# A change to a kernel

A Trainium2 kernel in raw Bass for eight cores. Each change is traced through the code before it is run; then its result is given, and at the end why.

## The inputs

From the reference program:

~~~python
D_MODEL = 1024
BATCH = 16
SEQ = 2048
DEPTH = 4
N_MIXERS = 3
D_FF = 4 * D_MODEL
N_GROUPS = 4
GROUP_DIM = D_MODEL // N_GROUPS
POOL_WINDOWS = (2, 4, 8, 16)
CONV_WIDTH = 31
CONV_PAD = CONV_WIDTH // 2
D_CONV = D_MODEL
NORM_EPS = 1e-6
LN_EPS = 1e-5
RES_SCALE = (2 * DEPTH) ** -0.5
kernel_name = 'hybrid_pool_conv_fourier_encoder'
def setup_inputs(seed: int = 0) -> dict:
    key = jax.random.key(seed)
    keys = iter(jax.random.split(key, 64))
    f32 = jnp.float32
    def dense(shape, fan_in, scale=1.0):
        return jax.random.normal(next(keys), shape, f32) * (scale * fan_in ** -0.5)
    def gain(n):
        return 1.0 + 0.02 * jax.random.normal(next(keys), (n,), f32)
    def bias(n):
        return 0.02 * jax.random.normal(next(keys), (n,), f32)
    inp = {'x': jax.random.normal(next(keys), (BATCH, SEQ, D_MODEL), f32)}
    def mlp_params(i):
        inp[f'l{i}_norm_mlp'] = gain(D_MODEL)
        inp[f'l{i}_mlp_up'] = dense((D_MODEL, D_FF), D_MODEL)
        inp[f'l{i}_mlp_down'] = dense((D_FF, D_MODEL), D_FF, RES_SCALE)
    def pool_params(i):
        inp[f'l{i}_norm_mix'] = gain(D_MODEL)
        inp[f'l{i}_pool_w_in'] = dense((D_MODEL, D_MODEL), D_MODEL)
        inp[f'l{i}_pool_w_group'] = dense((N_GROUPS, GROUP_DIM, GROUP_DIM), GROUP_DIM)
        inp[f'l{i}_pool_scale'] = gain(D_MODEL)
        inp[f'l{i}_pool_w_out'] = dense((D_MODEL, D_MODEL), D_MODEL, RES_SCALE)
        mlp_params(i)
    def conv_params(i):
        inp[f'l{i}_norm_mix'] = gain(D_MODEL)
        inp[f'l{i}_conv_w_in'] = dense((D_MODEL, 2 * D_CONV), D_MODEL)
        inp[f'l{i}_conv_dw'] = dense((CONV_WIDTH, D_CONV), CONV_WIDTH)
        inp[f'l{i}_conv_dw_bias'] = bias(D_CONV)
        inp[f'l{i}_conv_ln_g'] = gain(D_CONV)
        inp[f'l{i}_conv_ln_b'] = bias(D_CONV)
        inp[f'l{i}_conv_w_out'] = dense((D_CONV, D_MODEL), D_CONV, RES_SCALE)
        mlp_params(i)
    def fourier_params(i):
        inp[f'l{i}_norm_mix'] = gain(D_MODEL)
        inp[f'l{i}_fourier_w_in'] = dense((D_MODEL, D_MODEL), D_MODEL)
        inp[f'l{i}_fourier_w_out'] = dense((D_MODEL, D_MODEL), D_MODEL, RES_SCALE)
        mlp_params(i)
    pool_params(0)
    conv_params(1)
    fourier_params(2)
    pool_params(3)
    inp['final_norm'] = gain(D_MODEL)
    return inp
~~~

## The kernel

This version passes the check below. Parts that the changes do not touch are left out, as marked.

~~~python
import math
import numpy as np
import ml_dtypes
import concourse.bass as bass
import concourse.mybir as mybir
from concourse.bass_utils import run_bass_kernel_spmd
F32 = mybir.dt.float32
BF16 = mybir.dt.bfloat16
AF = mybir.ActivationFunctionType
ALU = mybir.AluOpType
POOL_WINDOWS = (2, 4, 8, 16)
CONV_W = 31
CONV_PAD = 15
NORM_EPS = 1e-6
LN_EPS = 1e-5
TT = 512
GRAN = 256
class Cfg:
    def __init__(self, S=2048, D=1024, FF=4096, NSEQ=2, kinds=("pool", "conv", "four", "pool"),
                 layer_ids=None, final=True, SL=512, arena_bytes=220160, dma_scratch=8192):
        self.S, self.D, self.FF, self.NSEQ = S, D, FF, NSEQ
        self.kinds = tuple(kinds)
        self.layer_ids = tuple(layer_ids) if layer_ids is not None else tuple(range(len(kinds)))
        self.final = final
        self.DC = D // 128
        self.GC = self.DC // 4
        self.DG = D // 4
        self.NT = S // TT
        self.TC = S // 128
        self.SL = SL
        self.arena_bytes = arena_bytes
        self.dma_scratch = dma_scratch
        assert D % 512 == 0 and S % TT == 0 and FF % SL == 0 and self.TC % 2 == 0
def vec_layout(cfg):
    lay, off = {}, 0
    def put(name, n):
        nonlocal off
        lay[name] = off
        off += n
    DC = cfg.DC
    for kind, li in zip(cfg.kinds, cfg.layer_ids):
# ... lines 42 to 52 left out
def weight_names(cfg):
    names = []
    for kind, li in zip(cfg.kinds, cfg.layer_ids):
        if kind == "pool":
            names += [(f"l{li}_pool_w_in", (cfg.D, cfg.D)), (f"l{li}_pool_w_gt", (128, 4 * cfg.GC * cfg.DG)),
                      (f"l{li}_pool_w_out", (cfg.D, cfg.D))]
        elif kind == "conv":
            names += [(f"l{li}_conv_w_in", (cfg.D, 2 * cfg.D)), (f"l{li}_conv_w_out", (cfg.D, cfg.D)),
                      (f"l{li}_conv_wsel", (128, cfg.D // 16 * 40))]
        else:
            names += [(f"l{li}_fourier_w_in_t", (cfg.D, cfg.D)), (f"l{li}_fourier_w_out_perm", (cfg.D, cfg.D)),
                      (f"l{li}_fourier_w_out_x", (128, cfg.D))]
        names += [(f"l{li}_mlp_up", (cfg.D, cfg.FF)), (f"l{li}_mlp_down", (cfg.FF, cfg.D))]
    return names
def pack_vecs(cfg, inputs):
    lay, nv = vec_layout(cfg)
    DC = cfg.DC
    V = np.zeros((128, nv), np.float32)
    def colmajor(v):
        return np.asarray(v, np.float32).reshape(DC, 128).T
    for name, off in lay.items():
# ... lines 74 to 89 left out
def const_tables(cfg):
# ... lines 91 to 96 left out
    DG, GC, S, TC, NT = cfg.DG, cfg.GC, cfg.S, cfg.TC, cfg.NT
# ... lines 98 to 111 left out
    def trig(f, tt_, kk):
        return f(2.0 * np.pi * ((np.outer(tt_, kk) % S).astype(np.float64)) / S)
# ... lines 114 to 119 left out
    def chunks(x):
        return x.reshape(x.shape[0] // 128, 128, x.shape[1]).transpose(1, 0, 2).reshape(128, -1)
# ... lines 122 to 124 left out
class Op:
    __slots__ = ("eng", "build", "deps", "signal", "count", "chan", "group", "seq", "waits", "gend")
class Prog:
    ENG = ("pe", "act", "dve", "pool", "sp")
    def __init__(self):
        self.ops = {e: [] for e in self.ENG}
        self.lastw = {}
        self.readers = {}
        self.chan_ops = {}
        self.gcache = {}
        self.seq = 0
# ... lines 136 to 138 left out
        dims = ap.ap
        key = (ap.tensor.name, ap.offset, dims, str(ap.dtype))
# ... lines 141 to 145 left out
        off = ap.offset % pstep if pstep > 0 else ap.offset
# ... lines 147 to 163 left out
    def add(self, eng, build, reads=(), writes=(), chan=None, group=None):
        op = Op()
        op.eng, op.build, op.chan, op.group, op.signal = eng, build, chan, group, False
        op.seq = self.seq
        self.seq += 1
        deps = {}
        def dep(d):
            if d is None:
                return
            if d.chan is None and d.eng == "pe" and eng == "pe" and chan is None:
                return
            if chan is not None and d.chan == chan and d.group == group:
                return
            key = ("c", d.chan) if d.chan else ("e", d.eng)
            cur = deps.get(key)
            if cur is None or d.seq > cur.seq:
                deps[key] = d
        rg = set()
        for ap in reads:
            rg.update(self.gran(ap))
        wg = set()
        for ap in writes:
            wg.update(self.gran(ap))
        for g in rg:
            dep(self.lastw.get(g))
        for g in wg:
            dep(self.lastw.get(g))
            rd = self.readers.get(g)
            if rd:
                for r in rd.values():
                    dep(r)
        mykey = ("c", chan) if chan else ("e", eng)
        for g in rg:
            if g not in wg:
                self.readers.setdefault(g, {})[mykey] = op
        for g in wg:
            self.lastw[g] = op
            self.readers[g] = {}
        op.deps = list(deps.values())
        for d in op.deps:
            d.signal = True
        self.ops[eng].append(op)
        if chan:
            self.chan_ops.setdefault(chan, []).append(op)
        return op
    def finalize(self):
# ... lines 210 to 225 left out
        for e in self.ENG:
            waited = {}
            for op in self.ops[e]:
                w = []
                for d in op.deps:
                    if d.chan:
                        key, val = ("c", d.chan), d.gend
                    else:
                        key, val = ("e", d.eng), d.count
                    if waited.get(key, 0) < val:
                        waited[key] = val
                        w.append((key, val))
                op.waits = w
    def sem_keys(self):
        keys = [("e", e) for e in self.ENG if any(o.chan is None for o in self.ops[e])]
        keys += [("c", ch) for ch in self.chan_ops]
        return keys
    def emit(self, block, sems, final_waits):
        attr = {"pe": "tensor", "act": "scalar", "dve": "vector", "pool": "gpsimd", "sp": "sync"}
        for e in self.ENG:
            ops = self.ops[e]
            if not ops:
                continue
            def body(eng, ops=ops, e=e):
                for op in ops:
                    for key, val in op.waits:
                        eng.wait_ge(sems[key], val)
                    ins = op.build(eng)
                    if op.chan:
                        ins.then_inc(sems[("c", op.chan)], 16)
                    elif op.signal:
                        ins.then_inc(sems[("e", e)], 1)
                if e == "sp":
                    for key, val in final_waits:
                        eng.wait_ge(sems[key], val)
            getattr(block, attr[e])(body)
def al(x, a=GRAN):
    return (x + a - 1) // a * a
class Rot:
    def __init__(self, items):
        self.items = list(items)
        self.i = 0
    def next(self):
        v = self.items[self.i % len(self.items)]
        self.i += 1
        return v
class Builder:
    def __init__(self, cfg):
        self.cfg = cfg
        self.P = Prog()
        self.nc = bass.Bass("TRN2", target_bir_lowering=False, dynamic_dma_scratch_size=cfg.dma_scratch)
        self.out_final = []
    def mm(self, out, lhsT, rhs, start, stop):
        self.P.add("pe", lambda e: e.matmul(out, lhsT, rhs, start=start, stop=stop),
                   reads=[lhsT, rhs], writes=[out])
    def act(self, out, in_, func, bias=None, scale=None, eng="act"):
        reads = [in_]
        kw = {}
        if bias is not None:
            kw["bias"] = bias
            if not isinstance(bias, (int, float)):
                reads.append(bias)
        if scale is not None:
            kw["scale"] = scale
            if not isinstance(scale, (int, float)):
                reads.append(scale)
        self.P.add(eng, lambda e: e.activation(out, in_, func, **kw), reads=reads, writes=[out])
    def tt(self, out, in0, in1, op, eng="dve"):
        self.P.add(eng, lambda e: e.tensor_tensor(out, in0, in1, op), reads=[in0, in1], writes=[out])
    def ts(self, out, in0, s1, op0, s2=None, op1=None, eng="dve"):
        reads = [in0] + [s for s in (s1, s2) if s is not None and not isinstance(s, (int, float))]
        if op1 is None:
            self.P.add(eng, lambda e: e.tensor_scalar(out, in0, s1, None, op0), reads=reads, writes=[out])
        else:
            self.P.add(eng, lambda e: e.tensor_scalar(out, in0, s1, s2, op0, op1), reads=reads, writes=[out])
    def scan(self, out, in0, in1):
        self.P.add("dve", lambda e: e.tensor_tensor_scan(out, in0, in1, 0.0, ALU.add, ALU.subtract),
                   reads=[in0, in1], writes=[out])
    def stt(self, out, in0, scalar, in1, op0, op1, eng="dve"):
        reads = [in0, in1] + ([] if isinstance(scalar, (int, float)) else [scalar])
        self.P.add(eng, lambda e: e.scalar_tensor_tensor(out, in0, scalar, in1, op0, op1),
                   reads=reads, writes=[out])
    def copy(self, out, in_, eng="dve"):
        if eng == "act":
            self.act(out, in_, AF.Copy)
        else:
            self.P.add(eng, lambda e: e.tensor_copy(out, in_), reads=[in_], writes=[out])
    def recip(self, out, in_):
        self.P.add("dve", lambda e: e.reciprocal(out, in_), reads=[in_], writes=[out])
    def memset(self, ap, val, eng="dve"):
        self.P.add(eng, lambda e: e.memset(ap, val), writes=[ap])
    def dma(self, q, chan, group, out, in_, **kw):
        return self.P.add(q, lambda e: e.dma_start(out=out, in_=in_, **kw), reads=[in_], writes=[out],
                          chan=chan, group=group)
    def view(self, off, dtype, dims):
        esz = 2 if dtype == BF16 else 4
        n = 1
        for d in dims:
            n *= d
        nb = n * esz
        assert off % 4 == 0 and nb % 4 == 0, (off, nb)
        assert off + nb <= self.cfg.arena_bytes, ("arena overflow", off, nb, self.cfg.arena_bytes)
        ap = self.arena[:, off // 4:(off + nb) // 4]
        if dtype != F32:
            ap = ap.bitcast(dtype)
        if len(dims) == 2:
            ap = ap.rearrange("p (a b) -> p a b", a=dims[0])
        elif len(dims) == 3:
            ap = ap.rearrange("p (a b c) -> p a b c", a=dims[0], b=dims[1])
        return ap
    def slab_plan(self):
        cfg = self.cfg
        D, DC, FF, SL = cfg.D, cfg.DC, cfg.FF, cfg.SL
        W = self.wdram
        plan = []
        ns = FF // SL
        assert ns == 8 and 2 * DC * 128 * 8 == self.W_SLOT
        def rows(ap):
            return ap.rearrange("(kc p) n -> p kc n", p=128)
        p = 0
        for q in range(cfg.NSEQ):
            for kind, li in zip(cfg.kinds, cfg.layer_ids):
                if kind == "pool":
                    win, wo = W[f"l{li}_pool_w_in"], W[f"l{li}_pool_w_out"]
                    plan.append(((q, li, "in"), p, [(0, (DC, D), rows(win))]))
                    plan.append(((q, li, "out"), 1 - p, [(0, (DC, D), rows(wo))]))
                elif kind == "conv":
                    win, wo = W[f"l{li}_conv_w_in"], W[f"l{li}_conv_w_out"]
                    hw = D // 2
                    for h in range(2):
                        plan.append(((q, li, "in", h), (p, 1 - p)[h],
                                     [(0, (DC, hw), rows(win[:, h * hw:(h + 1) * hw])),
                                      (DC * hw * 2, (DC, hw), rows(win[:, D + h * hw:D + (h + 1) * hw]))]))
                    plan.append(((q, li, "out"), p, [(0, (DC, D), rows(wo))]))
                else:
                    win, wo = W[f"l{li}_fourier_w_in_t"], W[f"l{li}_fourier_w_out_perm"]
                    plan.append(((q, li, "in"), p, [(0, (DC, D), rows(win))]))
                    plan.append(((q, li, "out"), 1 - p, [(0, (DC, D), rows(wo))]))
                if kind != "pool":
                    p = 1 - p
                up, dn = W[f"l{li}_mlp_up"], W[f"l{li}_mlp_down"]
                for s in (0, 1, 2, 3, 6, 4, 7, 5):
                    slot = s - 4 if s >= 6 else (p + s) % 2
                    plan.append(((q, li, s), slot,
                                 [(0, (DC, SL), rows(up[:, s * SL:(s + 1) * SL])),
                                  (DC * SL * 2, (SL // 128, D), rows(dn[s * SL:(s + 1) * SL, :]))]))
        self.w_free = [True] * 4
        self.w_map = {}
        return plan
    def w_issue(self):
        while self.w_issued < len(self.plan) and self.w_free[self.plan[self.w_issued][1]]:
            key, slot, pieces = self.plan[self.w_issued]
            self.w_free[slot] = False
            views = []
            for (off, dims, src) in pieces:
                dst = self.view(self.W_SLOTS[slot] + off, BF16, dims)
                views.append(dst)
                if self.w_issued == 0 and self.cfg.kinds[0] == "pool":
                    q = dims[1] // 4
                    for g in range(3, -1, -1):
                        self.dma("pool", f"wf{g}", key, dst[:, :, g * q:(g + 1) * q], src[:, :, g * q:(g + 1) * q])
                elif self.w_issued == 1:
                    self.P.add("pool", lambda e, dst=dst, src=src: e.dma_start(out=dst, in_=src),
                               reads=[src, self.X[:, :, 2 * TT:3 * TT]], writes=[dst], chan=f"w{slot}", group=key)
                else:
                    self.dma("pool", f"w{slot}", key, dst, src)
            self.w_map[key] = (slot, views)
            self.w_issued += 1
    def w_get(self, *key):
        self.w_issue()
        return self.w_map[(self.seq_i,) + key][1]
    def w_release(self, *key):
        slot, _v = self.w_map[(self.seq_i,) + key]
        self.w_free[slot] = True
        self.w_issue()
    def vcol(self, name, c, n=1):
        o = self.vlay[name] + c
        return self.VEC[:, o:o + n]
    class NormState:
        def __init__(self, gname, final=False, seq=0, late=False):
            self.gname, self.final, self.seq, self.late = gname, final, seq, late
            self.pending = None
            self.deferred = []
            self.done = set()
            self.after = None
            self.loadq = []
    def emit_pre(self, n, j):
        sl = slice(j * TT, (j + 1) * TT)
        for c in range(self.cfg.DC):
            if n.late:
                self.act(self.H[:, c, sl], self.X[:, c, sl], AF.Copy, scale=self.vcol(n.gname, c))
                self.act(self.SQT[:, c, :], self.X[:, c, sl], AF.Square)
            else:
                self.act(self.H[:, c, sl], self.X[:, c, sl], AF.Square)
        n.pending = j
    def flush_stats(self, n):
        cfg = self.cfg
        j = n.pending
        if j is None:
            return
        n.pending = None
        if n.final and n.loadq:
            self._ready(n.after, n.loadq.pop(0), False)
        sl = slice(j * TT, (j + 1) * TT)
        bank = self.rotS.next()
        for c in range(cfg.DC):
            sq = self.SQT[:, c, :] if n.late else self.H[:, c, sl]
            self.mm(bank, self.ONES, sq, c == 0, c == cfg.DC - 1)
        r = self.RT[j] if n.late else self.RS.next()
        self.act(r, bank, AF.Ln, bias=self.vcol("eps", 0), scale=1.0 / cfg.D)
        self.act(r, r, AF.Exp, scale=-0.5)
        if n.late:
            n.done.add(j)
            return
        def scale(c):
            dst = self.O[j][:, c, :] if n.final else self.H[:, c, sl]
            self.stt(dst, self.X[:, c, sl], self.vcol(n.gname, c), r, ALU.mult, ALU.mult)
            if c < cfg.DC - 1:
                return
            if n.final:
                self.out_final.append(self.dma("sp", f"out{j // 3}", ("o", n.seq, j),
                                               self.outT[n.seq][:, sl].rearrange("(c p) t -> p c t", p=128),
                                               self.O[j]))
                if n.after is not None:
                    self.load_x_tile(n.seq + 1, j)
                    n.loadq.append(j)
            n.done.add(j)
        self.dveq += [(scale, c) for c in range(cfg.DC)]
    def dve_pop(self, k=None):
        while self.dveq and k != 0:
            f, c = self.dveq.pop(0)
            f(c)
            k = None if k is None else k - 1
    def flush_post(self, n):
        self.flush_stats(n)
        self.dve_pop()
    def flush_now(self):
        self.flush_post(self.cur)
    def load_x_tile(self, s, j):
        sl = slice(j * TT, (j + 1) * TT)
        self.dma("sp", f"xin{j}", ("x", s, j), self.X[:, :, sl],
                 self.xT[s][:, sl].rearrange("(c p) t -> p c t", p=128))
    def _ready(self, n, j, drain=True):
        if n is None:
            return
        if self.h_free:
            self.flush_stats(n)
            if drain:
                self.dve_pop()
            self.emit_pre(n, j)
        else:
            n.deferred.append(j)
    def x_ready(self, j):
        self._ready(self.nxt, j)
    def drain(self, n):
        if n is None:
            return
        assert self.h_free
        while n.deferred:
            self.flush_post(n)
            self.emit_pre(n, n.deferred.pop(0))
    def need_H(self, j):
        n = self.cur
        while j not in n.done:
            assert self.h_free
            if self.dveq:
                self.dve_pop()
            elif n.pending is not None:
                self.flush_post(n)
            elif n.deferred:
                self.emit_pre(n, n.deferred.pop(0))
            else:
                raise AssertionError(("H tile never produced", j))
    def rms_stats_sq(self, j):
        raise NotImplementedError
    def proj_residual(self, wout, src_of_kc, j, nk):
        cfg = self.cfg
        sl = slice(j * TT, (j + 1) * TT)
        for oc in range(cfg.DC):
            bank = self.rotA.next()
            for kc in range(nk):
                self.mm(bank, wout[:, kc, oc * 128:(oc + 1) * 128], src_of_kc(kc), kc == 0, kc == nk - 1)
            self.tt(self.X[:, oc, sl], self.X[:, oc, sl], bank, ALU.add)
        self.x_ready(j)
    def mlp(self, li, order):
        cfg = self.cfg
        DC, SL, NT = cfg.DC, cfg.SL, cfg.NT
        FCS = SL // 128
        nslab = cfg.FF // SL
        assert nslab >= 2
        flex = self.FLEX
        A = [self.view(flex + i * FCS * TT * 2, BF16, (FCS, TT)) for i in range(2)]
# ... lines 518 to 520 left out
        last = nslab - 2
# ... lines 522 to 537 left out
        def down(i):
            s, j = steps[i]
            wd = self.w_get(li, s)[1]
            sl = slice(j * TT, (j + 1) * TT)
            a = A[i % 2]
            for dc in range(DC):
                bank = self.rotD.next()
                for fc in range(FCS):
                    self.mm(bank, wd[:, fc, dc * 128:(dc + 1) * 128], a[:, fc, :], fc == 0, fc == FCS - 1)
                self.tt(self.X[:, dc, sl], self.X[:, dc, sl], bank, ALU.add)
                self.dve_pop(1)
                if s == last and dc == 3 and self.nxt is not None:
                    self.flush_stats(self.nxt)
            if s == nslab - 1:
                self.x_ready(j)
            if (s, j) == steps[i] and (i + 1 == len(steps) or all(t[0] != s for t in steps[i + 1:])):
                self.w_release(li, s)
        up(0)
        for i in range(len(steps)):
# ... lines 557 to 559 left out
    def pool_layer(self, li):
        cfg = self.cfg
        DC, GC, DG, S, NT = cfg.DC, cfg.GC, cfg.DG, cfg.S, cfg.NT
        PL = 16
        L = PL + S + 8
        off = self.FLEX
        NU = 4
        Ub = []
        for _i in range(NU):
            Ub.append(self.view(off, F32, (L,))); off += L * 4
        assert off >= self.RT_OFF + NT * TT * 4 + DC * TT * 2
        Pm = self.view(off, BF16, (DC, S)); off += DC * S * 2
        off = self.FLEX_END - L * 4 - DC * DG * 2
        T = self.view(off, F32, (L,))
        WGT = self.view(off, F32, (DC, DG)); off += L * 4
        WGS = self.view(off, BF16, (DC, DG)); off += DC * DG * 2
        assert off <= self.FLEX_END and self.FLEX + DC * S * 2 + NU * L * 4 <= self.FLEX_END - L * 4 - DC * DG * 2
        (win,) = self.w_get(li, "in")
        (wout,) = self.w_get(li, "out")
        self.dma("sp", "wgt", (li, self.seq_i), WGT, self.wdram[f"l{li}_pool_w_gt"])
        for kc in range(DC):
            self.act(WGS[:, kc, :], WGT[:, kc, :], AF.Copy, scale=self.vcol(f"l{li}_pool_scale", kc))
        eo = self.vlay["edges"]
        chunks = [g * GC + oc for g in range(3, -1, -1) for oc in range(GC)]
        for u in Ub:
            self.memset(u[:, 0:PL], 0.0)
            self.memset(u[:, PL + S:L], 0.0)
        def stageA(i, tiles):
            ci = chunks[i]
            u = Ub[i % NU]
            for j in tiles:
                self.need_H(j)
                bank = self.rotA.next()
                for kc in range(DC):
                    self.mm(bank, win[:, kc, ci * 128:(ci + 1) * 128], self.H[:, kc, j * TT:(j + 1) * TT],
                            kc == 0, kc == DC - 1)
                self.act(u[:, PL + j * TT:PL + (j + 1) * TT], bank, AF.Copy)
        def stageB(i):
            ci = chunks[i]
            g = ci // GC
            w = POOL_WINDOWS[g]
            half = w // 2
            u = Ub[i % NU]
            if w >= 8:
                n = S + half - 1
                self.scan(T[:, 0:n], u[:, PL:PL + n], u[:, PL - 2 * half:PL - 2 * half + n])
                tw = T[:, half - 1:half - 1 + S]
            else:
                b0 = PL - half
                n = S + w - 2
                self.tt(T[:, 0:n], u[:, b0:b0 + n], u[:, b0 + 1:b0 + 1 + n], ALU.add)
                if w == 4:
                    self.tt(T[:, 0:S], T[:, 0:S], T[:, 2:2 + S], ALU.add)
                tw = T[:, 0:S]
            ee = tw.rearrange("p (a b) -> p a b", b=half)[:, 0:S // half:S // half - 1, :]
            el = self.VEC[:, eo + g * 16:eo + g * 16 + w].rearrange("p (a b) -> p a b", a=2)
            self.tt(ee, ee, el, ALU.mult)
            self.stt(Pm[:, ci, :], tw, 1.0 / w, u[:, PL:PL + S], ALU.mult, ALU.subtract)
        def compose(g):
            bs = []
            for mc in range(GC):
                for nh in range(2):
                    bank = self.rotA.next()
                    for kd in range(GC):
                        self.mm(bank, WGS[:, g * GC + kd, mc * 128:(mc + 1) * 128],
                                wout[:, g * GC + kd, nh * 512:(nh + 1) * 512], kd == 0, kd == GC - 1)
                    bs.append((mc, nh, bank))
            for mc, nh, bank in bs:
                self.act(wout[:, g * GC + mc, nh * 512:(nh + 1) * 512], bank, AF.Copy)
        first = self.seq_i == 0 and li == cfg.layer_ids[0]
        for j in range(NT - 1):
            if j == NT - 2 and not first:
                self.flush_now()
            for i in range(NU):
                stageA(i, [j])
        for g in range(4):
            compose(g)
        for i in range(DC):
            stageA(i, [NT - 1] if i < NU else range(NT))
            stageB(i)
        self.w_release(li, "in")
        ebanks = [self.rotA.next() for _ in range(6)]
        for n, ci in enumerate(chunks):
            for oc in range(6):
                self.mm(ebanks[oc], wout[:, ci, oc * 128:(oc + 1) * 128], Pm[:, ci, 0:TT], n == 0, n == DC - 1)
        for j in range(NT):
            sl = slice(j * TT, (j + 1) * TT)
            for oc in range(DC):
                if j == 0 and oc < 6:
# ... lines 649 to 656 left out
    def conv_layer(self, li):
        cfg = self.cfg
        DC, S, NT, D = cfg.DC, cfg.S, cfg.NT, cfg.D
        P8, NQ = 8, 5
        NG, TAU = D // 16, S // P8
        VW = TAU + 4
# ... lines 663 to 666 left out
        VP = self.view(vp0, BF16, (NG, VW))
        CP = self.view(base, F32, (NG, TAU))
        r2 = al(vp0 + NG * VW * 2)
        off = r2
        VS = []
        for _i in range(2):
            VS.append(self.view(off, BF16, (P8, TAU))); off += S * 2
        SG = Rot([self.view(off + i * TT * 4, F32, (TT,)) for i in range(2)]); off += 2 * TT * 4
        WSEL = self.view(off, BF16, (NG * NQ, P8)); off += NG * NQ * P8 * 2
        TW = []
        for _i in range(3):
            TW.append(self.view(off, BF16, (2 * NQ, 16, P8))); off += 2 * NQ * 128 * 2
        SQP = []
# ... lines 680 to 682 left out
        off = r2
        ST = self.view(off, BF16, (DC, P8, TAU)); off += DC * S * 2
# ... lines 685 to 687 left out
        MEAN = self.view(off, F32, (TAU,)); off += TAU * 4
        RSTD = self.view(off, F32, (TAU,)); off += TAU * 4
        MSQ = self.RS.next()[:, 0:TAU]
# ... lines 691 to 713 left out
        def spread(c):
            for g in range(8):
                self.dma("sp", f"vp{c % 2}", (li, self.seq_i, c), VP[:, c * 8 + g, 2:2 + TAU],
                         VS[c % 2][16 * g:16 * g + 16, :, :])
# ... lines 718 to 730 left out
        (wout,) = self.w_get(li, "out")
        def build(i):
            self.tt(TW[i % 3], self.MASK.rearrange("p (a b) -> p a b", a=16).unsqueeze(1)
                    .broadcast_to([128, 2 * NQ, 16, P8]),
                    WSEL[:, i * 2 * NQ:(i + 1) * 2 * NQ, :].unsqueeze(2).broadcast_to([128, 2 * NQ, 16, P8]),
                    ALU.mult)
        sbank = self.rotS.next()
        def stats(i):
            sq = SQP[i % 3]
            for h in range(2):
                self.mm(sbank, self.RONE, sq[:, h, :, :], i == 0 and h == 0, i == NG // 2 - 1 and h == 1)
        build(0)
        build(1)
        for i in range(NG // 2):
            bank = self.rotA.next()
            T = TW[i % 3]
# ... lines 747 to 765 left out
        self.act(RSTD, RSTD, AF.Exp, scale=-0.5)
# ... lines 767 to 799 left out
    def four_layer(self, li):
        cfg = self.cfg
        DC, GC, DG, S, NT, D = cfg.DC, cfg.GC, cfg.DG, cfg.S, cfg.NT, cfg.D
        assert GC == 2 and DG == 256 and S == 2048 and D == 1024
        NCOL = DG + 2
        off = self.FLEX
        WAB = self.view(off, BF16, (DC, 4, NCOL))
        QT = self.view(off, BF16, (4, 1026)); off = al(off + DC * 4 * NCOL * 2)
        AB = self.view(off, BF16, (17, 512)); off += 17 * 512 * 2
        A9 = self.view(off, BF16, (9, 128)); off = al(off + 9 * 128 * 2)
        PT = self.view(off, BF16, (5, 1026))
        HEb = [self.view(off + i * 2052, BF16, (1026,)) for i in range(2)]
        HOb = [self.view(off + 4104 + i * 2052, BF16, (1026,)) for i in range(2)]
        off = al(off + 5 * 1026 * 2)
        TB = self.view(off, BF16, (5 * 514 + 12 * 512,))
        CE = TB[:, 0:5 * 514].rearrange("p (a b) -> p a b", a=5)
        CO, SE, SO = [TB[:, 5 * 514 + i * 2048:5 * 514 + (i + 1) * 2048].rearrange("p (a b) -> p a b", a=4)
                      for i in range(3)]
        off = al(off + (5 * 514 + 12 * 512) * 2)
        W9 = self.view(off, BF16, (D,)); off += D * 2
        HX = self.view(off, BF16, (DC, 128)); off += DC * 128 * 2
# ... lines 821 to 824 left out
        (wout,) = self.w_get(li, "out")
        WS = wt
# ... lines 827 to 829 left out
        n = 0
        def evac(out, in_, scale=None):
            nonlocal n
            if n % 2 == 0:
                if scale is None:
                    self.copy(out, in_, eng="act")
                else:
                    self.act(out, in_, AF.Copy, scale=scale)
            elif scale is None:
                self.copy(out, in_, eng="dve")
            else:
                self.ts(out, in_, scale, ALU.mult)
            n += 1
        def compose(dc):
            for g in range(4):
                bank = self.rotS.next()
                for kc in range(GC):
                    self.mm(bank[:, 0:NCOL], wt[:, g * GC + kc, dc * 128:(dc + 1) * 128], self.CSC[:, kc, :],
                            kc == 0, kc == GC - 1)
                self.copy(WAB[:, dc, g, :], bank[:, 0:NCOL], eng="act")
# ... lines 850 to 864 left out
        def folds(kc):
            h = Hf[kc]
            he, ho, hc = HEb[kc % 2], HOb[kc % 2], Hc[kc]
            self.tt(he[:, 1:1024], h[:, 1:1024], h[:, 2047:1024:-1], ALU.add)
            self.tt(ho[:, 1:1024], h[:, 1:1024], h[:, 2047:1024:-1], ALU.subtract)
            self.tt(hc[:, 0, 1:512], he[:, 1:512], he[:, 1023:512:-1], ALU.add)
            self.tt(hc[:, 1, 1:512], he[:, 1:512], he[:, 1023:512:-1], ALU.subtract)
            self.tt(hc[:, 2, 1:512], ho[:, 1:512], ho[:, 1023:512:-1], ALU.subtract)
            self.tt(hc[:, 3, 1:512], ho[:, 1:512], ho[:, 1023:512:-1], ALU.add)
        def lhs(u, kc):
            if u == 16:
                return HX[:, kc, :]
            return Hc[kc][:, u // 4, (u % 4) * 128:(u % 4 + 1) * 128]
        def rhs(u, kc):
            o = 0 if (u < 8 or u == 16) else 128
            return WAB[:, kc, :, o:o + 128]
        first = [0, 4, 8, 12, 1, 5]
        banks = [self.rotA.next() for _ in first]
        for kc in range(DC):
# ... lines 884 to 904 left out
        scale = 1.0 / math.sqrt(S)
        UE, UO, VE, VO = (0, 1, 2, 3, 16), (4, 5, 6, 7), (8, 9, 10, 11), (12, 13, 14, 15)
        def ce_l(g, i):
            return AB[:, UE[i], g * 128:(g + 1) * 128] if g < 4 else A9[:, i, :]
        def co_l(g, i):
            return AB[:, UO[i], g * 128:(g + 1) * 128] if g < 4 else A9[:, 5 + i, :]
# ... lines 911 to 938 left out
        def we(g, oc):
            return WS[:, g, oc * 128:(oc + 1) * 128] if g < 4 else W9[:, oc * 128:(oc + 1) * 128]
# ... lines 941 to 968 left out
        self.w_release(li, "in")
        self.h_free = True
        self.drain(self.nxt)
    def finish(self, s):
        cfg = self.cfg
        if not cfg.final:
            self.out_final.append(self.dma("sp", "out0", ("o", s), self.outT[s].rearrange("(c p) t -> p c t", p=128),
                                           self.X))
            return
        for j in range(cfg.NT):
            self.need_H(j)
        n = self.cur
        while n.loadq:
            self._ready(n.after, n.loadq.pop(0))
    def build(self):
        cfg = self.cfg
        nc = self.nc
        DC, S, D = cfg.DC, cfg.S, cfg.D
        lay, nv = vec_layout(cfg)
        self.vlay = lay
        xT = nc.dram_tensor("xT", [cfg.NSEQ, D, S], F32, kind="ExternalInput").ap()
        vecs = nc.dram_tensor("vecs", [128, nv], F32, kind="ExternalInput").ap()
        cmat = nc.dram_tensor("cmat", [128, 384], BF16, kind="ExternalInput").ap()
        has_four = "four" in cfg.kinds
        if has_four:
            dftc = nc.dram_tensor("dftc", [128, cfg.GC, cfg.DG + 2], BF16, kind="ExternalInput").ap()
            self.dtab = nc.dram_tensor("dtab", [128, 5 * 514 + 12 * 512], BF16, kind="ExternalInput").ap()
        self.wdram = {}
        for name, shape in weight_names(cfg):
            self.wdram[name] = nc.dram_tensor(name, list(shape), F32, kind="ExternalInput").ap()
        self.outT = nc.dram_tensor("outT", [cfg.NSEQ, D, S], F32, kind="ExternalOutput").ap()
        off = 0
        self.X_OFF = off; off += DC * S * 4
        self.H_OFF = off; off += DC * S * 2
        nvb = (nv * 4 + 3) // 4 * 4
        small = nvb + 384 * 2 + (cfg.GC * (cfg.DG + 2) * 2 if has_four else 0) + 2 * TT * 4
        self.W_SLOT = max(DC * cfg.SL * 2 + (cfg.SL // 128) * D * 2, DC * D * 2)
        self.W_SLOT = (self.W_SLOT + 255) // 256 * 256
# ... lines 1007 to 1012 left out
        with nc.allow_low_precision("bf16 matmul operands, fp32 accumulation"), \
                nc.sbuf_tensor("arena", [128, cfg.arena_bytes // 4], F32) as arena, \
                nc.psum_tensor("ps", [128, 8, TT], F32) as ps:
            self.arena = arena
            def flexview(off_, dtype, dims):
                return real_view(off_, dtype, dims)
            so = self.SM_OFF
            self.VEC = self.view(so, F32, (nv,)); so += nvb
            CM = self.view(so, BF16, (384,)); so += 768
# ... lines 1022 to 1039 left out
            if has_four:
                self.dma("sp", "c0", "c", self.CSC, dftc)
            self.h_free = True
            self.RT_OFF = self.FLEX + 14336
            self.RT = [self.view(self.RT_OFF + i * TT * 4, F32, (TT,)) for i in range(cfg.NT)]
            self.SQT = self.view(self.RT_OFF + cfg.NT * TT * 4, BF16, (DC, TT))
            ooff = self.RT_OFF + cfg.NT * TT * 4 + DC * TT * 2
            self.W_SLOTS = [self.W_OFF, self.W_OFF + self.W_SLOT, ooff, ooff + self.W_SLOT]
            ooff += 2 * self.W_SLOT
            self.O = [self.view(o, F32, (DC, TT)) for o in (ooff, ooff, ooff, self.W_SLOTS[2])]
            assert ooff + DC * TT * 4 <= self.FLEX_END, (ooff, self.FLEX, self.FLEX_END, nv, self.SM_OFF)
            self.plan = self.slab_plan()
            self.w_issued = 0
            self.xT = xT
            NS = Builder.NormState
            norms = []
            for s in range(cfg.NSEQ):
                row = []
                for kind, li in zip(cfg.kinds, cfg.layer_ids):
                    row.append(NS(f"l{li}_norm_mix", seq=s))
                    row.append(NS(f"l{li}_norm_mlp", seq=s, late=True))
                if cfg.final:
                    row.append(NS("final_norm", final=True, seq=s))
                else:
                    row.append(None)
                norms.append(row)
            if cfg.final:
                for s in range(cfg.NSEQ - 1):
                    norms[s][-1].after = norms[s + 1][0]
            self.cur = self.nxt = None
            for s in range(cfg.NSEQ):
                self.seq_i = s
                row = norms[s]
                if s == 0 or not cfg.final:
                    for j in range(cfg.NT):
                        self.load_x_tile(s, j)
                        self._ready(row[0], j)
                k = 0
                for kind, li in zip(cfg.kinds, cfg.layer_ids):
# ... lines 1079 to 1092 left out
            P = self.P
# ... lines 1094 to 1100 left out
            with contextlib.ExitStack() as es:
                sems = {}
                for k in keys:
                    sems[k] = es.enter_context(nc.semaphore(f"s_{k[0]}_{k[1]}"))
# ... lines 1105 to 1107 left out
_KINDS = ("pool", "conv", "four", "pool")
def make_in_maps(cfg, inputs, x_shards):
# ... lines 1110 to 1121 left out
    for kind, li in zip(cfg.kinds, cfg.layer_ids):
# ... lines 1123 to 1140 left out
        DG = cfg.DG
# ... lines 1142 to 1151 left out
    for xs in x_shards:
# ... lines 1153 to 1156 left out
def kernel(**inputs):
    x = np.asarray(inputs["x"], np.float32)
    B, S, D = x.shape
    ncores = 8
    nseq = B // ncores
    cfg = Cfg(S=S, D=D, FF=4 * D, NSEQ=nseq, kinds=_KINDS, final=True)
    xT = np.ascontiguousarray(x.transpose(0, 2, 1))
# ... lines 1164 to 1167 left out
    outT = np.concatenate([np.asarray(r["outT"]) for r in res.results], axis=0)
    return np.ascontiguousarray(outT.transpose(0, 2, 1)).astype(np.float32)
~~~

## The check

Each version is built for the chip and then run in the instruction-level simulator with its race detector on. The run must end, and the outputs must be finite and agree with the reference within bounds. A version can fail by a data race, a semaphore race, a deadlock, NaN or inf, wrong values, a read of memory that it has not written, or a refusal by the build. The simulator fills memory that was never written with NaN and refuses most reads of bytes that still belong to an earlier tile. The race detector takes semaphore waits and drains, with what follows from them, as order. Queue order serves between TensorE's matmuls and transposes, except in the row-tile case below; on another engine it does not order a compute instruction's write after an earlier compute instruction's read, whatever the distance. It also counts as data races, when nothing orders them, two engines on one PSUM bank and 32-partition quadrant, reads included; two matmuls from different row tiles of one tiling mode into one bank and quadrant; and two Pool instructions in which different Q7 cores both read or both write the same 16 partitions, the cores being counted from each operand's start partition. A wait on an engine's compute instruction covers its earlier compute instructions. Most reads of SBUF or PSUM bytes last written under another tensor's name are refused, padding included.

## Change 1, to the kernel above

~~~diff
--- before.py
+++ after.py
@@ -335,7 +335,7 @@
         return ap
     def slab_plan(self):
         cfg = self.cfg
-        D, DC, FF, SL = cfg.D, cfg.DC, cfg.FF, cfg.SL
+        D, DC, FF, SL, S = cfg.D, cfg.DC, cfg.FF, cfg.SL, cfg.S
         W = self.wdram
         plan = []
         ns = FF // SL
@@ -348,6 +348,8 @@
                 if kind == "pool":
                     win, wo = W[f"l{li}_pool_w_in"], W[f"l{li}_pool_w_out"]
                     plan.append(((q, li, "in"), p, [(0, (DC, D), rows(win))]))
+                    if q > 0 and li == cfg.layer_ids[0] and cfg.final:
+                        plan.append(((q, li, "x"), 1 - p, [(0, (DC, TT), rows(self.xT[q][:, S - TT:S]))]))
                     plan.append(((q, li, "out"), 1 - p, [(0, (DC, D), rows(wo))]))
                 elif kind == "conv":
                     win, wo = W[f"l{li}_conv_w_in"], W[f"l{li}_conv_w_out"]
@@ -378,7 +380,7 @@
             self.w_free[slot] = False
             views = []
             for (off, dims, src) in pieces:
-                dst = self.view(self.W_SLOTS[slot] + off, BF16, dims)
+                dst = self.view(self.W_SLOTS[slot] + off, F32 if key[2] == "x" else BF16, dims)
                 views.append(dst)
                 if self.w_issued == 0 and self.cfg.kinds[0] == "pool":
                     q = dims[1] // 4
@@ -404,11 +406,13 @@
     class NormState:
         def __init__(self, gname, final=False, seq=0, late=False):
             self.gname, self.final, self.seq, self.late = gname, final, seq, late
-            self.pending = None
+            self.pending = []
+            self.xsrc = {}
+            self.rsrc = None
             self.deferred = []
             self.done = set()
             self.after = None
-            self.loadq = []
+            self.dst = {}
     def emit_pre(self, n, j):
         sl = slice(j * TT, (j + 1) * TT)
         for c in range(self.cfg.DC):
@@ -416,41 +420,69 @@
                 self.act(self.H[:, c, sl], self.X[:, c, sl], AF.Copy, scale=self.vcol(n.gname, c))
                 self.act(self.SQT[:, c, :], self.X[:, c, sl], AF.Square)
             else:
-                self.act(self.H[:, c, sl], self.X[:, c, sl], AF.Square)
-        n.pending = j
+                x = n.xsrc[j][:, c, :] if j in n.xsrc else self.X[:, c, sl]
+                self.act(self.H[:, c, sl], x, AF.Square)
+        n.pending.append(j)
     def flush_stats(self, n):
         cfg = self.cfg
-        j = n.pending
-        if j is None:
+        if not n.pending:
             return
-        n.pending = None
-        if n.final and n.loadq:
-            self._ready(n.after, n.loadq.pop(0), False)
+        j = n.pending.pop(0)
         sl = slice(j * TT, (j + 1) * TT)
         bank = self.rotS.next()
         for c in range(cfg.DC):
             sq = self.SQT[:, c, :] if n.late else self.H[:, c, sl]
             self.mm(bank, self.ONES, sq, c == 0, c == cfg.DC - 1)
-        r = self.RT[j] if n.late else self.RS.next()
+        r = self.RT[j] if n.late or n.rsrc else self.RS.next()
         self.act(r, bank, AF.Ln, bias=self.vcol("eps", 0), scale=1.0 / cfg.D)
         self.act(r, r, AF.Exp, scale=-0.5)
         if n.late:
             n.done.add(j)
             return
+        if n.final:
+            tail = n.after is None and j == cfg.NT - 1
+            o = n.dst[j]
+            for c in range(cfg.DC):
+                self.stt(o[:, c, :], self.X[:, c, sl], self.vcol(n.gname, c), r, ALU.mult, ALU.mult,
+                         eng="dve" if tail else "pool")
+                if tail and c % 2 == 1 or not tail and c == cfg.DC - 1:
+                    c0 = c - 1 if tail else 0
+                    self.out_final.append(self.dma(
+                        "sp", f"out{j}", ("o", n.seq, j),
+                        self.outT[n.seq][c0 * 128:(c + 1) * 128, sl].rearrange("(c p) t -> p c t", p=128),
+                        o[:, c0:c + 1, :]))
+            if n.after is not None:
+                self.load_x_tile(n.seq + 1, j)
+            n.done.add(j)
+            return
         def scale(c):
-            dst = self.O[j][:, c, :] if n.final else self.H[:, c, sl]
-            self.stt(dst, self.X[:, c, sl], self.vcol(n.gname, c), r, ALU.mult, ALU.mult)
-            if c < cfg.DC - 1:
-                return
-            if n.final:
-                self.out_final.append(self.dma("sp", f"out{j // 3}", ("o", n.seq, j),
-                                               self.outT[n.seq][:, sl].rearrange("(c p) t -> p c t", p=128),
-                                               self.O[j]))
-                if n.after is not None:
-                    self.load_x_tile(n.seq + 1, j)
-                    n.loadq.append(j)
-            n.done.add(j)
+            x = n.xsrc[j][:, c, :] if j in n.xsrc else self.X[:, c, sl]
+            self.stt(self.H[:, c, sl], x, self.vcol(n.gname, c), r, ALU.mult, ALU.mult)
+            if c == cfg.DC - 1:
+                n.done.add(j)
         self.dveq += [(scale, c) for c in range(cfg.DC)]
+    def fin_hook(self, six, j, dc):
+        n = self.nxt
+        a = n.after
+        if dc == 3 and six and j >= 1:
+            self.flush_stats(n)
+            if a is not None and j == 2:
+                a.xsrc[2] = n.dst[0]
+                self.dma("sp", "xs", ("xs", n.seq), n.dst[0],
+                         self.xT[n.seq + 1][:, 2 * TT:3 * TT].rearrange("(c p) t -> p c t", p=128))
+        if a is not None:
+            if dc == 7 and six and j >= 2:
+                self.emit_pre(a, j - 2)
+            if dc == 3 and not six and j >= 2:
+                self.flush_stats(a)
+                if j == 3:
+                    self.emit_pre(a, 2)
+        if dc == 7 and not six:
+            if j == 3 and a is not None:
+                a.xsrc[3] = self.w_map[(n.seq + 1, self.cfg.layer_ids[0], "x")][1][0]
+                self.emit_pre(a, 3)
+                n.dst[3] = a.xsrc[3]
+            self.emit_pre(n, j)
     def dve_pop(self, k=None):
         while self.dveq and k != 0:
             f, c = self.dveq.pop(0)
@@ -490,7 +522,7 @@
             assert self.h_free
             if self.dveq:
                 self.dve_pop()
-            elif n.pending is not None:
+            elif n.pending:
                 self.flush_post(n)
             elif n.deferred:
                 self.emit_pre(n, n.deferred.pop(0))
@@ -546,9 +578,12 @@
                     self.mm(bank, wd[:, fc, dc * 128:(dc + 1) * 128], a[:, fc, :], fc == 0, fc == FCS - 1)
                 self.tt(self.X[:, dc, sl], self.X[:, dc, sl], bank, ALU.add)
                 self.dve_pop(1)
-                if s == last and dc == 3 and self.nxt is not None:
+                if self.nxt is not None and self.nxt.final:
+                    if s >= last:
+                        self.fin_hook(s == last, j, dc)
+                elif s == last and dc == 3 and self.nxt is not None:
                     self.flush_stats(self.nxt)
-            if s == nslab - 1:
+            if s == nslab - 1 and not (self.nxt is not None and self.nxt.final):
                 self.x_ready(j)
             if (s, j) == steps[i] and (i + 1 == len(steps) or all(t[0] != s for t in steps[i + 1:])):
                 self.w_release(li, s)
@@ -575,10 +610,7 @@
         WGS = self.view(off, BF16, (DC, DG)); off += DC * DG * 2
         assert off <= self.FLEX_END and self.FLEX + DC * S * 2 + NU * L * 4 <= self.FLEX_END - L * 4 - DC * DG * 2
         (win,) = self.w_get(li, "in")
-        (wout,) = self.w_get(li, "out")
         self.dma("sp", "wgt", (li, self.seq_i), WGT, self.wdram[f"l{li}_pool_w_gt"])
-        for kc in range(DC):
-            self.act(WGS[:, kc, :], WGT[:, kc, :], AF.Copy, scale=self.vcol(f"l{li}_pool_scale", kc))
         eo = self.vlay["edges"]
         chunks = [g * GC + oc for g in range(3, -1, -1) for oc in range(GC)]
         for u in Ub:
@@ -627,16 +659,42 @@
             for mc, nh, bank in bs:
                 self.act(wout[:, g * GC + mc, nh * 512:(nh + 1) * 512], bank, AF.Copy)
         first = self.seq_i == 0 and li == cfg.layer_ids[0]
-        for j in range(NT - 1):
-            if j == NT - 2 and not first:
-                self.flush_now()
-            for i in range(NU):
-                stageA(i, [j])
-        for g in range(4):
+        begun = {}
+        if self.fin is not None:
+            for j in range(NT - 1):
+                for i in range(NU):
+                    stageA(i, [j])
+                if j < 2:
+                    self.flush_stats(self.cur)
+                    self.dve_pop()
+                if j == 1:
+                    self.flush_stats(self.fin)
+                    self.fin = None
+                    self.w_release(li, "x")
+            begun = {i: NT - 1 for i in range(NU)}
+        elif first:
+            for j in range(NT - 1):
+                for i in range(NU):
+                    stageA(i, [j])
+            begun = {i: NT - 1 for i in range(NU)}
+        else:
+            stageA(0, range(NT - 1))
+            stageA(1, range(NT - 1))
+            self.flush_now()
+            stageA(2, range(NT - 1))
+            begun = {i: NT - 1 for i in range(3)}
+        for i in range(DC):
+            stageA(i, range(begun.get(i, 0), NT))
+            if i == 0:
+                for kc in range(DC):
+                    self.act(WGS[:, kc, :], WGT[:, kc, :], AF.Copy, scale=self.vcol(f"l{li}_pool_scale", kc))
+            stageB(i)
+            if i == 5:
+                (wout,) = self.w_get(li, "out")
+            if i == 6:
+                compose(3)
+        for g in (2, 1, 0):
             compose(g)
-        for i in range(DC):
-            stageA(i, [NT - 1] if i < NU else range(NT))
-            stageB(i)
         self.w_release(li, "in")
         ebanks = [self.rotA.next() for _ in range(6)]
         for n, ci in enumerate(chunks):
@@ -975,11 +1033,10 @@
             self.out_final.append(self.dma("sp", "out0", ("o", s), self.outT[s].rearrange("(c p) t -> p c t", p=128),
                                            self.X))
             return
-        for j in range(cfg.NT):
-            self.need_H(j)
-        n = self.cur
-        while n.loadq:
-            self._ready(n.after, n.loadq.pop(0))
+        if self.cur.after is None:
+            self.flush_stats(self.cur)
+        else:
+            self.fin = self.cur
     def build(self):
         cfg = self.cfg
         nc = self.nc
@@ -993,6 +1050,7 @@
         if has_four:
             dftc = nc.dram_tensor("dftc", [128, cfg.GC, cfg.DG + 2], BF16, kind="ExternalInput").ap()
             self.dtab = nc.dram_tensor("dtab", [128, 5 * 514 + 12 * 512], BF16, kind="ExternalInput").ap()
+        self.xT = xT
         self.wdram = {}
         for name, shape in weight_names(cfg):
             self.wdram[name] = nc.dram_tensor(name, list(shape), F32, kind="ExternalInput").ap()
@@ -1046,11 +1104,10 @@
             ooff = self.RT_OFF + cfg.NT * TT * 4 + DC * TT * 2
             self.W_SLOTS = [self.W_OFF, self.W_OFF + self.W_SLOT, ooff, ooff + self.W_SLOT]
             ooff += 2 * self.W_SLOT
-            self.O = [self.view(o, F32, (DC, TT)) for o in (ooff, ooff, ooff, self.W_SLOTS[2])]
+            self.O = [self.view(o, F32, (DC, TT)) for o in (ooff, ooff, self.W_SLOTS[2], self.W_SLOTS[3])]
             assert ooff + DC * TT * 4 <= self.FLEX_END, (ooff, self.FLEX, self.FLEX_END, nv, self.SM_OFF)
             self.plan = self.slab_plan()
             self.w_issued = 0
-            self.xT = xT
             NS = Builder.NormState
             norms = []
             for s in range(cfg.NSEQ):
@@ -1066,6 +1123,10 @@
             if cfg.final:
                 for s in range(cfg.NSEQ - 1):
                     norms[s][-1].after = norms[s + 1][0]
+                    norms[s + 1][0].rsrc = True
+                for s in range(cfg.NSEQ):
+                    norms[s][-1].dst = dict(zip(range(4), self.O))
+            self.fin = None
             self.cur = self.nxt = None
             for s in range(cfg.NSEQ):
                 self.seq_i = s
~~~

### Trace

1. The diff, hunk by hunk:
- `slab_plan`: an "x" entry, slot `1 - p`, before "out" of sequence 1's first pool layer.
- `w_issue`: F32 view for "x".
- `NormState`: `pending` is a list; `xsrc`, `rsrc`, `dst` are new.
- `emit_pre`/`flush_stats`: sources from `xsrc`; `RT[j]` when `rsrc`; the final scale goes to Pool, or to DVE for the tail, with channels `out{j}`.
- `fin_hook`: new, called from `down` for slabs 6 and 7.
- `need_H`: list test.
- `pool_layer`: WGS scaling, `w_get("out")` and compose move later; `fin` branch.
- `finish`: flushes one tile, or stores `self.fin`.
- `build`: `xT` set earlier; `O` becomes ooff, ooff, slot 2, slot 3; `rsrc`, `dst` and `fin` are set.

2. Slots. Pool keeps p, conv and four flip it, so p is 0 again for layer 3 and for sequence 1. In layer 3's MLP the slabs 0,1,2,3,6,4,7,5 take slots 0,1,0,1,2,0,3,1. Sequence 1 then has "in" in slot 0, "x" in slot 1, "out" in slot 1. The "x" piece is 8*512*4 = 16384 B, equal to `W_SLOT`. It can be issued once slab 5 is released. `self.xT` is set before `slab_plan` reads it. The plan index 1 is still (0,0,"out"), so the special branch of `w_issue` is unaffected.

3. Step order in `mlp`. The `steps` list is left out. The printed lines limit it: the old code called `x_ready(j)` after slab 7 and flushed at dc 3 of slab 6. The hook emits tile j at the end of (7,j), flushes one tile per (6,j) with j>=1, and `finish` leaves exactly one tile. That count fits (6,0),(7,0),(6,1),(7,1),...,(6,3),(7,3). If slab 6 ran a tile ahead, (6,3) would flush tile 1 into ooff over the fetched x tile 2 and two final tiles would stay pending, so that order would fail as well.

4. Hook run, tiles 0 and 1.
(7,0) dc7: final squares go into H tile 0.
(6,1) dc3: tile 0 is scaled into `O[0]` = ooff, stored, and X tile 0 is reloaded.
(6,2) dc3: tile 1 goes into `O[1]`, the same bytes. Is the tile 0 store finished? `add` records the DMA as a reader of those granules, so the Pool write waits on its channel. Then "xs" loads x tile 2 into ooff, ordered after the `out1` store the same way. This closes.

5. Tile 2. (7,2) dc7 emits it. At (6,3) dc3, `self.flush_stats(n)` takes tile 2 with `o = n.dst[j]` = `O[2]` = `W_SLOTS[2]`. Who else uses slot 2? `slot = s - 4 if s >= 6` gives slab 6 slot 2, and this call sits inside `down` for slab 6 itself, at dc 3 of 8. The down weights are the second piece, at offset `DC * SL * 2` = 8192, dims (4,1024) bf16, bytes 8192 to 16383. `O[2]` is (8,512) fp32, bytes 0 to 16383, so c=4..7 covers rows fc=0..3 exactly. `w_release(li, 6)` comes only after this loop.

6. Could an order save it? Matmuls for dc 0..3 are already recorded as readers, so Pool waits for them. Those for dc 4..7 are added after the Pool writes, reading `wd[:, fc, dc * 128:(dc + 1) * 128]`. `dep(self.lastw.get(g))` makes them wait for the Pool writes. The result is synchronised and therefore no race, but the lhsT bytes are now fp32 outputs read as bf16. The former `O[2]` was ooff, clear of this slot.

7. What kind of value follows? Every second bf16 element is the low half of an fp32 product, with close to arbitrary bits. About 1 in 256 has an all-ones exponent. The reads for dc 4..7 cover 128 * 4 * 512 = 262144 elements, about 131072 of them low halves, hence some 500 NaN or inf weights. They multiply A and are added to `X[:, 4..7, tile 3]`. The final square sum of tile 3 then spreads NaN over its columns. This happens already in sequence 0, and again in sequence 1.

8. Next-sequence statistics. a: pre 0 at (6,2), flush at (7,2); pre 1 at (6,3), flush at (7,3) dc3, then pre 2; pre 3 at (7,3) dc7. Pending is [2,3] on entering the pool layer. There `Ub` starts at FLEX with 8288 B each, while `RT[2]` is FLEX+18432..20480. `Ub[2]` starts at 16576, so `RT[2]` covers its elements 464..975, times 448..959. `stageA(2,[0])` has written times 0..511 when `flush_stats(self.cur)` writes `RT[2]`. Times 448..511 of that chunk are lost. `RT[3]` likewise covers times 960..1471 after tile 1 was written. This is a second, finite fault in sequence 1.

9. Does x tile 2 survive at ooff until its scale? ooff is FLEX+30720+32768 = FLEX+63488, up to +79872. The WGT DMA, issued at layer start, lands at FLEX_END-12384 for 8192 B. X, H, two slots and the known small tables take at least 136968 B of 220160, if no unseen region moves them, so FLEX_END is at most about FLEX+83192 and WGT starts by about FLEX+70808. It overwrites part of the tile before `scale` reads it. The offset lines are left out, so this fault is secondary, and finite.

10. Remaining places.
- Pool `scalar_tensor_tensor` has SBUF operands only, so no PSUM rule is touched. The Trainium skill does not say whether that opcode is accepted there; a small build risk stays.
- The four tail stores share channel and group, so they count as one group and no semaphore wait splits them.
- `w_get(li,"out")` at i==5 needs slot 1; `w_release(li,"x")` comes at j==1, and the tracked store of tile 3 orders the load.
- compose after stageB reads WGS, written at i==0; closes.
- Pool's queue holds instructions in program order whose dependencies all lie earlier in that order, so no cycle forms.

11. Weighing. The slot 2 overwrite comes first, in sequence 0, on every schedule, with order enforced by the tracker. Its product is NaN or inf, not merely wrong numbers. The RT overlap and the WGT overlap come later and are finite. The forecast is NaN or inf in the MLP of layer 3 and in output tile 3.

Verdict before the run: it produces NaN or inf (chance of passing: 4 in 100).

### Result

The version was refused by the build.

~~~text
ValueError: I-44601: Engine Pool is invalid for TensorScalarPtr instruction. Must be DVE. A scalar_tensor_tensor runs only on the Vector engine (DVE), and the compiler refuses the program. Use nc.vector.scalar_tensor_tensor
  line 1167, in build: P.emit(block, sems, list(finals.items()))
  line 261, in emit: getattr(block, attr[e])(body)
  line 253, in body: ins = op.build(eng)
  line 306, in <lambda>: self.P.add(eng, lambda e: e.scalar_tensor_tensor(out, in0, scalar, in1, op0, op1),
~~~

## Trying a fix

The message says `scalar_tensor_tensor` (TensorScalarPtr) is refused on Pool. Its lines 253 and 306 are the emit call and the lambda in `stt`. The change set this off with `eng="dve" if tail else "pool"`: every final tile but the tail goes to Pool. The default, DVE, is needed. Mended too: step 5's slot 2 write, by flushing tile 2 after dc 7; step 8's RT overlap, by using `RS` again (`Ub[2]`'s head memset, bytes 16576 to 16639, also hits `RT[1]`); step 9's WGT load, moved behind the `fin` branch. A further slip: at (7,3) `emit_pre(a, 3)` and `emit_pre(n, j)` both write H tile 3 before either is flushed. Slot 3, idle until `Pm`, must take the final squares.

~~~diff
--- before.py
+++ after.py
@@ -409,5 +409,5 @@
             self.pending = []
             self.xsrc = {}
-            self.rsrc = None
+            self.sq = {}
             self.deferred = []
             self.done = set()
@@ -422,5 +422,5 @@
             else:
                 x = n.xsrc[j][:, c, :] if j in n.xsrc else self.X[:, c, sl]
-                self.act(self.H[:, c, sl], x, AF.Square)
+                self.act(n.sq[j][:, c, :] if j in n.sq else self.H[:, c, sl], x, AF.Square)
         n.pending.append(j)
     def flush_stats(self, n):
@@ -432,7 +432,7 @@
         bank = self.rotS.next()
         for c in range(cfg.DC):
-            sq = self.SQT[:, c, :] if n.late else self.H[:, c, sl]
+            sq = self.SQT[:, c, :] if n.late else n.sq[j][:, c, :] if j in n.sq else self.H[:, c, sl]
             self.mm(bank, self.ONES, sq, c == 0, c == cfg.DC - 1)
-        r = self.RT[j] if n.late or n.rsrc else self.RS.next()
+        r = self.RT[j] if n.late else self.RS.next()
         self.act(r, bank, AF.Ln, bias=self.vcol("eps", 0), scale=1.0 / cfg.D)
         self.act(r, r, AF.Exp, scale=-0.5)
@@ -444,6 +444,5 @@
             o = n.dst[j]
             for c in range(cfg.DC):
-                self.stt(o[:, c, :], self.X[:, c, sl], self.vcol(n.gname, c), r, ALU.mult, ALU.mult,
-                         eng="dve" if tail else "pool")
+                self.stt(o[:, c, :], self.X[:, c, sl], self.vcol(n.gname, c), r, ALU.mult, ALU.mult)
                 if tail and c % 2 == 1 or not tail and c == cfg.DC - 1:
                     c0 = c - 1 if tail else 0
@@ -465,5 +464,5 @@
         n = self.nxt
         a = n.after
-        if dc == 3 and six and j >= 1:
+        if dc == (7 if j == 3 else 3) and six and j >= 1:
             self.flush_stats(n)
             if a is not None and j == 2:
@@ -483,4 +482,5 @@
                 self.emit_pre(a, 3)
                 n.dst[3] = a.xsrc[3]
+                n.sq[3] = self.view(self.W_SLOTS[3], BF16, (self.cfg.DC, TT))
             self.emit_pre(n, j)
     def dve_pop(self, k=None):
@@ -611,5 +611,4 @@
         assert off <= self.FLEX_END and self.FLEX + DC * S * 2 + NU * L * 4 <= self.FLEX_END - L * 4 - DC * DG * 2
         (win,) = self.w_get(li, "in")
-        self.dma("sp", "wgt", (li, self.seq_i), WGT, self.wdram[f"l{li}_pool_w_gt"])
         eo = self.vlay["edges"]
         chunks = [g * GC + oc for g in range(3, -1, -1) for oc in range(GC)]
@@ -684,4 +683,5 @@
             stageA(2, range(NT - 1))
             begun = {i: NT - 1 for i in range(3)}
+        self.dma("sp", "wgt", (li, self.seq_i), WGT, self.wdram[f"l{li}_pool_w_gt"])
         for i in range(DC):
             stageA(i, range(begun.get(i, 0), NT))
@@ -1124,5 +1124,4 @@
                 for s in range(cfg.NSEQ - 1):
                     norms[s][-1].after = norms[s + 1][0]
-                    norms[s + 1][0].rsrc = True
                 for s in range(cfg.NSEQ):
                     norms[s][-1].dst = dict(zip(range(4), self.O))
~~~

With every final scale on DVE the build should pass. Tile 2 then enters slot 2 behind all slab 6 reads, and the final squares of tile 3 fill 8192 of slot 3's 16384 bytes. `RS` has two slots; queued scales of tiles 0 to 3 are popped before their slot returns. New ordering follows the tracker, so no cycle should form. The risk lies in left-out lines: the step order in `mlp` and any old use of `pending`. Chance of passing: 73 in 100.

The patched version passed the check.

The pass confirms the move to DVE, and the patch cures the build fault. It ran in the simulator only, not on a chip. It gives up the change's Pool scaling and delays tile 2's flush from dc 3 to dc 7. The other hunks were not tested alone, so the faults they address are not proven by a run. The (6,j), (7,j) order and `RS`'s two slots rest on left-out lines.

## Why change 1 failed

The deciding rule comes from the message: `scalar_tensor_tensor` runs only on the Vector engine. `Prog.add` only stores the lambda, so the refusal comes when `emit` builds Pool's list. In the kernel before the change, the printed calls of `stt`, the final scale included, kept the default `eng="dve"`, and that protected them.

On a chip. The build refuses this version, so no program exists and nothing reaches a chip.

The trace in hindsight. Step 10 went wrong. It reached the right instruction, found the PSUM rule satisfied and left the opcode as "a small build risk". Operand memory was checked; whether Pool may run the opcode was not settled, though `eng="dve" if tail else "pool"` is the only printed place that sends `stt` to Pool. A build refusal precedes any value, so step 11 should have ranked this doubt by when it would strike.

Steps 5 to 9 find faults that no run shows, since the failing version was never built; the patched version changes the lines they rest on all together. Step 11's "comes first" holds only for a program that gets built, and its forecast of NaN or inf was wrong for this version. Step 8 also lists the square pass of the next sequence's tile 3 at (7,3) without noting that the final norm's squares go into the same H tile at once. It passes over `RT[1]` too, which the head memset of `Ub[2]` and `stageA(2,[0])` would overwrite before any scale of tile 1 still queued could read it.

To carry over. When a change puts an instruction on another engine, settle whether that engine accepts the opcode as well as the operands' memory, and rank an unsettled build doubt ahead of faults that need a run.
